# A change to a kernel

A Trainium2 kernel in raw Bass. Each change is traced through the code before it is run; then its result is given, and at the end why.

## The inputs

From the reference program:

~~~python
D_MODEL = 1024
BATCH = 1
SEQ = 256
DEPTH = 1
PLE_DIM = 256
EPS = 1e-6
GLA_HEADS = 4
GLA_DK = D_MODEL // 2 // GLA_HEADS
GLA_DV = D_MODEL // GLA_HEADS
GLA_RANK = 16
GLA_TAU = 16.0
GLA_CHUNK = 64
GLA_QK_W = GLA_HEADS * GLA_DK
GLA_V_W = GLA_HEADS * GLA_DV
ATT_GROUPS = ((128, 1), (512, 4), (2048, 16))
ATT_HEADS_PER_GROUP = 4
ATT_HEAD_DIM = 128
N_ATT_GROUPS = len(ATT_GROUPS)
N_ATT_HEADS = N_ATT_GROUPS * ATT_HEADS_PER_GROUP
ATT_W = ATT_HEADS_PER_GROUP * ATT_HEAD_DIM
ATT_BLOCK = 128
REL_BUCKETS = 32
REL_MAX_DIST = 2048
D_FF = 4 * D_MODEL
NEG_INF = -1e30
SPLIT_SIZES = (GLA_QK_W, GLA_QK_W, GLA_V_W, GLA_V_W, GLA_RANK,
               N_ATT_GROUPS * 3 * ATT_W, 2 * D_MODEL)
IN_COLS = sum(SPLIT_SIZES)
DEPTH_2 = 2
CHUNK = 64
N_MIXERS = 2
N_CONV_LAYERS = (DEPTH_2 + 1) // 2
N_MLA_LAYERS = DEPTH_2 // 2
D_FF_2 = 2816
FFN_RES_WEIGHT = 0.5
CONV_WIDTH = 31
N_HEADS = 8
QK_NOPE = 128
QK_ROPE = 64
V_HEAD = 128
Q_LORA = 512
KV_LORA = 256
Q_BLOCK = 128
def setup_inputs(seed=0):
    out = dict(first_inputs(seed))
    for name, value in second_inputs(seed + 1).items():
        if name != "x":
            out[name + "_2"] = value
    return out
def setup_inputs(seed=0):
    import zlib
    import numpy as np
    out = dict(_drawn_inputs(seed))
    spreads = {}
    factors = {'ln1': 3.483,
     'b_a': 3.555,
     'gla_gn': 7.559,
     'ln2': 3.054,
     'ln3': 54.508,
     'ffn_norm1_2': 5.117,
     'mix_norm_2': 4.343,
     'ffn_norm2_2': 5.973,
     'conv_norm_2': 4.15,
     'mla_q_norm_2': 8.0,
     'mla_kv_norm_2': 8.0,
     'final_norm_2': 8.084}
    for name, (base, spread) in spreads.items():
        noise = np.random.default_rng([zlib.crc32(name.encode()), seed]).standard_normal(out[name].shape)
        drawn = base * np.exp(spread * noise) if base else spread * noise
        out[name] = __import__('jax').numpy.asarray(drawn.astype(out[name].dtype))
    for name, factor in factors.items():
        out[name] = (out[name] * factor).astype(out[name].dtype)
    return out
~~~

## The kernel

This version passes the check below. Parts that the changes do not touch are left out, as marked.

~~~python
from contextlib import ExitStack
import numpy as np
import concourse.bass as bass
from concourse import mybir
F32 = mybir.dt.float32
F32R = mybir.dt.float32r
BF16 = mybir.dt.bfloat16
I32 = mybir.dt.int32
ACT = mybir.ActivationFunctionType
ALU = mybir.AluOpType
AX_X = mybir.AxisListType.X
P = 128
D = 1024
T = 256
NT = T // P
NC = D // P
EPS = 1e-6
W = 256
RING = 8
ROUND_AHEAD = 5
REST_AHEAD = 4
PLE = 256
GLA_H, GLA_DK, GLA_DV, GLA_RANK, GLA_CHUNK = 4, 128, 256, 16, 64
GLA_QK, GLA_V = GLA_H * GLA_DK, GLA_H * GLA_DV
ATT_GROUPS = ((128, 1), (512, 4), (2048, 16))
ATT_G, ATT_H, HD = 3, 4, 128
ATT_W = ATT_H * HD
REL_BUCKETS, REL_MAX_DIST = 32, 2048
NEG = -1e30
FF1, FF2 = 4 * D, 2816
CONV_W = 31
# ... lines 32 to 34 left out
BIAS_N = 384
# ... lines 36 to 39 left out
GAINS = (("ln1", 8), ("ln2", 8), ("ln3", 8), ("gla_gn", 8), ("ln_f", 8), ("ffn_norm1_2", 16),
         ("mix_norm_2", 16), ("ffn_norm2_2", 16), ("conv_norm_2", 8), ("mla_q_norm_2", 4),
         ("mla_kv_norm_2", 2), ("final_norm_2", 8))
GAIN_AT, _n = {}, 0
for _name, _c in GAINS:
    GAIN_AT[_name] = _n
    _n += _c
GAIN_N = _n
COPIES = [(h, q) for h in range(4) for q in range(4)]
COPIES_ACT, COPIES_DVE, COPIES_POOL = COPIES[0:5], COPIES[5:12], COPIES[12:16]
SILENT = ("conv", "ffn1_up0", )
# ... lines 51 to 58 stand in the diff
    out = np.zeros((REL_BUCKETS + 1, ATT_G, BIAS_N), np.float32)
    exact = REL_BUCKETS // 2
    for g, (win, dil) in enumerate(ATT_GROUPS):
        for j in range(BIAS_N):
# ... lines 63 to 84 left out
class Phase:
    def __init__(self, name, src, groups, kns, moving, evac, layout="F", width=W, loop=None):
        self.name, self.src, self.groups, self.kns = name, src, groups, kns
# ... lines 88 to 97 left out
    def halves(self, g):
# ... lines 99 to 101 left out
def program(nc, a, out):
    with ExitStack() as ctx:
        def sb(name, shape, dt=F32):
            return ctx.enter_context(nc.sbuf_tensor(name, shape, dt))
        def sem(name):
            return ctx.enter_context(nc.semaphore(name))
        guard = nc.sbuf_tensor("plain", [P, 64, T], F32)
        plain = guard.__enter__()
# ... lines 110 to 115 left out
        xa = sb("xa", [P, NC, 2, T], F32R)
        x = sb("x", [P, NC, T])
        extra = sb("extra", [P, 12, T])
        val = sb("val", [P, 2, T])
        lohalf = sb("lohalf", [P, 2, 2, T])
        t1 = sb("t1", [P, 2, T])
# ... lines 122 to 127 stand in the diff
        rstd2 = sb("rstd2", [P, T])
        root_tok = sb("root_tok", [P, NT])
        half_tok = sb("half_tok", [P, NT])
        sum_tok = sb("sum_tok", [P, NT, 4])
        rstd_tok = sb("rstd_tok", [P, NT])
        ident = sb("ident", [P, P])
        ones = sb("ones", [P, P])
        tri = sb("tri", [P, P])
        flip = sb("flip", [P, P])
        gain = sb("gain", [P, GAIN_N])
        taps = sb("taps", [P, 2 * P])
        quad = sb("quad", [P, 32])
        ropec = sb("ropec", [P, 1 + P])
        cos = sb("cos", [P, T])
        sin = sb("sin", [P, T])
        consts = sb("consts", [P, 3])
        gain_both = sb("gain_both", [P, NC])
        gain_sq = sb("gain_sq", [P, NC])
        blast = sb("blast", [P, 16])
# ... lines 147 to 150 left out
        wa2 = sbias[0:GLA_RANK + 1, 1, 0:2, :].rearrange("p a b -> p (a b)")
        ha = sbias[0:32, 1, 2, :]
        stat = sb("stat", [P, 24])
        gain_rows = logit[0:GAIN_N, 0:P]
        dw_rows = sbias[:, 0, 0, :]
        relrow = t1[0:REL_BUCKETS + 1, 0, 0:ATT_G * ATT_H]
        onehot = probT[0:REL_BUCKETS + 1, :]
        posi = t1[:, 1, :].bitcast(I32)
        bias_dram = nc.dram_tensor("bias_rows", (ATT_G, ATT_H, BIAS_N), F32, kind="Internal").ap()
        ps = ctx.enter_context(nc.psum_tensor("ps", [P, 2, 2, 512], F32))
        misc = ctx.enter_context(nc.psum_tensor("misc", [P, 4, 512], F32))
        misc_flat = misc[:, :, :].rearrange("p a b -> p (a b)")
        def units(u, n=1):
            return plain[:, u:u + n, :] if u < 64 else extra[:, u - 64:u - 64 + n, :]
        def unit(u):
            return units(u)[:, 0, :]
        def flat(u, n=1):
            return plain[:, u:u + n, :].rearrange("p a b -> p (a b)")
        def bcast(ap, n):
            return ap.unsqueeze(1).to_broadcast([P, n, ap.shape[-1]])
        relout = flat(56, 5)[0:ATT_H, 0:ATT_G * BIAS_N]
        def rows(ap):
            return ap.rearrange("(k p) n -> p k n", p=P)
        def cols(ap, at=0, width=W):
# ... lines 175 to 186 left out
        w_in = a["w_in"][0]
# ... lines 188 to 266 left out
        after = {"w_out": "mlp1", "mlp2": "w_pg", "pw2": "ffn2_up0", "ffn1_down0": "pw1", "ffn2_down0": "ffn1_up1",
                 "ffn1_down1": "mla_a", "w_o": "ffn2_up1"}
# ... lines 269 to 310 left out
        s_rows = sem("s_rows")
        s_setup = sem("s_setup")
# ... lines 313 to 334 left out
        ready = sem("ready")
        gate_in = sem("gate_in")
        gate_out = sem("gate_out")
        new_x = sem("new_x")
        squared = sem("squared")
        summed = sem("summed")
        norm_sum = sem("norm_sum")
        norm_root = sem("norm_root")
# ... lines 343 to 348 stand in the diff
        s_pe = sem("s_pe")
        s_dv = sem("s_dv")
        s_ac = sem("s_ac")
        order = {"pe": {}, "dv": {}, "ac": {}}
        def name_steps(engine, names):
            for n in names:
# ... lines 355 to 372 stand in the diff
        def pe_did(e, n):
            e.wait_ge(s_pe, order["pe"][n])
        def dv_did(e, n):
            e.wait_ge(s_dv, order["dv"][n])
        def ac_did(e, n):
            e.wait_ge(s_ac, order["ac"][n])
        def locate(s):
            return blocks[s]
# ... lines 381 to 400 stand in the diff
                    sp.dma_start(gain_row, a["final_norm_2"].partition_broadcast(P)).then_inc(s_gain_row, 16)
                if s0 >= RING:
                    sp.wait_ge(used, lin(s0 - RING + 1, RING, i))
# ... lines 404 to 409 left out
                for c, n, src in pieces:
                    sp.dma_start(raw[:, s0 % RING, 0:kn, 1, c:c + n], src).then_inc(raw_landed[s0 % RING], 16)
# ... lines 412 to 422 left out
            for h in range(2):
                for t in range(NT):
                    sp.wait_ge(scaled_act if t else scaled_dve, h + 1)
                    sp.dma_start(out[0][t * P:(t + 1) * P, h * D // 2:(h + 1) * D // 2],
                                 out_tok[:, t, h * D // 2:(h + 1) * D // 2]).then_inc(s_out, 16)
            sp.wait_ge(s_out, 16 * 4)
# ... lines 429 to 433 left out
        def _(pe):
            mm = nc.tensor.matmul
            def product_group(p, g, i, per, first):
# ... lines 437 to 440 left out
                for j, kn in enumerate(p.kns):
# ... lines 442 to 444 left out
                    for kk in range(kn):
# ... lines 446 to 450 left out
                        for c in range(p.width // P):
# ... lines 452 to 456 left out
                            if p.halves(g):
                                still, both = (wh, mov) if F else (mh, wboth)
                                mm(o, still, both.rearrange("p h t -> p (h t)"), start=st, stop=False,
                                   skip_group_check=True)
                                still, moves = (wl, mh) if F else (ml, wh)
                                last = mm(o[:, T:2 * T], still, moves, start=False, stop=en, skip_group_check=True)
                            else:
                                terms = [(wh, mh), (wh, ml), (wl, mh)] if F else [(mh, wh), (ml, wh), (mh, wl)]
                                for n, (still, moves) in enumerate(terms):
                                    last = mm(o[:, 0:T], still, moves, start=st and n == 0, stop=en and n == 2,
                                              skip_group_check=True)
# ... lines 468 to 480 left out
            def norm_sum_step(name, width=2, token=False):
# ... lines 482 to 485 left out
                for c in range(2):
                    last = mm(misc[:, 3, 0:T], ones[:, :], acc[:, c, :], start=(c == 0), stop=(c == 1),
                              skip_group_check=True)
                if token:
                    for t in range(NT):
                        for c in range(2):
                            last = mm(misc[:, 3, T + t:T + t + 1], acc[:, c, t * P:(t + 1) * P], ones[:, 0:1],
                                      start=False, stop=(c == 1), skip_group_check=True)
# ... lines 494 to 518 stand in the diff
                    pe.wait_ge(kept, 1)
                    for t in range(NT):
                        last = mm(misc[:, t, :], ha[0:GLA_RANK + 1, t * P:(t + 1) * P], wa2,
                                  start=True, stop=True)
                    last.then_inc(s_pe, 1)
                if k == "cum":
                    dv_did(pe, "log")
                    for h in range(GLA_H):
# ... lines 527 to 530 left out
                    last.then_inc(s_pe, 1)
                if k == "scores":
# ... lines 533 to 538 left out
                    last.then_inc(s_pe, 1)
# ... lines 540 to 543 left out
                    last.then_inc(s_pe, 1)
                if k in ("upd0", "upd2"):
                    ac_did(pe, "ktok")
                    dv_did(pe, "attn")
                    for n in range(2) if k == "upd0" else (2,):
# ... lines 549 to 551 left out
                        for h in range(GLA_H):
                            at = (n % 2) * 1024 + h * GLA_DV
                            last = mm(misc_flat[:, at:at + GLA_DV],
                                      flat(40, 4)[r:r + GLA_CHUNK, (h * NT + t) * P:(h * NT + t + 1) * P],
                                      plain[r:r + GLA_CHUNK, 8 + 2 * h + t, :],
                                      start=True, stop=True, skip_group_check=True)
# ... lines 558 to 583 stand in the diff
                if step == "qk":
                    o0, o1 = logit_banks(ng, par)
                    for g in range(ng):
                        for t, o in ((0, o0[:, g * P:(g + 1) * P]), (1, o1[:, g * T:(g + 1) * T])):
# ... lines 588 to 591 left out
                            if masked:
                                last = mm(o[:, t * P:(t + 1) * P], mask[:, 0, :], mask[:, 1, :], start=False, stop=True,
                                          skip_group_check=True)
                    last.then_inc(s_pe, 1)
                if step == "pT":
# ... lines 597 to 601 left out
                    last.then_inc(s_pe, 1)
                if step == "pv":
                    ac_did(pe, f"{name}.pT")
                    o = misc[:, 3, 0:T] if ng > 1 else ps[:, 0, par % 2, 0:T]
                    for g in range(ng):
                        mm(o[:, 0:P], value(g, 0), p0[:, g * P:(g + 1) * P], start=(g == 0), stop=False,
                           skip_group_check=True)
# ... lines 609 to 613 left out
                    last.then_inc(s_pe, 1)
# ... lines 615 to 635 left out
            def rope_turns():
# ... lines 637 to 642 left out
                mm(misc[:, 2, 0:T], ropec[:, 1:1 + P], plain[:, 6, :], start=True, stop=True).then_inc(s_pe, 1)
            def mla_head(h, step):
# ... lines 645 to 648 left out
                if step == "pv":
                    if h < 2:
                        pe.wait_ge(kept, by["ukv_v"].kept0 + 4)
                    else:
                        pe.wait_ge(ready, by["w_o"].ready + h - 1)
# ... lines 654 to 659 left out
            def tokens_of_x(t):
                if t == 0:
                    pe.wait_ge(new_x, new_x_at["ffn2_up1"] + 4)
                for k in range(NC):
                    last = transpose_to(misc_flat[:, t * D + k * P:t * D + (k + 1) * P], x[:, k, t * P:(t + 1) * P])
                last.then_inc(s_pe, 1)
            for p in phases:
                for groups, turns in p.segments():
# ... lines 668 to 672 left out
                    for g in groups:
# ... lines 674 to 679 left out
                            rope_turns()
                        if g == 0 and p.name in norm_at:
                            norm_sum_step(norm_at[p.name], token=p.name in ("ha", "ffn2_up1"))
                        if p.name == "ffn2_up1" and g in (18, 19):
# ... lines 684 to 689 stand in the diff
                            att_head(g // 2 - 1 if g else 3, "pv")
                        if p.name == "gates":
                            att_head(g // 2, "pT" if g % 2 else "qk")
                        if p.name == "w_pg" and g == 2:
# ... lines 694 to 698 left out
                            last.then_inc(s_pe, 1)
                        if p.name == "w_pg" and g == 3:
# ... lines 701 to 703 left out
                            last.then_inc(s_pe, 1)
# ... lines 705 to 721 left out
        def _(act):
            act_fn = nc.scalar.activation
            mine = [0]
            def step(ins):
                mine[0] += 1
                ins.then_inc(actq, 1)
                act.wait_ge(actq, mine[0])
            sides = [0]
            def settle():
                sides[0] += 1
                act.wait_ge(s_ac, sides[0])
            def round_block(p, g, j, s0, i):
                slot, kn = s0 % RING, p.kns[j]
                act.wait_ge(raw_landed[slot], lin(landed[s0], 16, i))
                nc.scalar.copy(wsplit[:, slot, 0:kn, 0, 0:p.width], raw[:, slot, 0:kn, 1, 0:p.width]
                               ).then_inc(hi_done, 1)
# ... lines 738 to 759 left out
            def square_pair(name, c, src):
                q = pairs[name][0] + c
                if name == "conv":
                    pe_did(act, f"conv{c}")
                else:
                    act.wait_ge(new_x, new_x_at[name] + (0 if name in SILENT else c + 1))
                if q >= 2:
                    act.wait_ge(summed, q - 1)
                if name == "ln_f":
                    for k in range(2):
                        last = act_fn(sq[:, q % 2, k, :], src[:, k, :], ACT.Square,
                                      scale=gain_sq[:, 2 * c + k:2 * c + k + 1])
                    last.then_inc(squared, 1)
                else:
                    act_fn(sq[:, q % 2, :, :], src, ACT.Square).then_inc(squared, 1)
# ... lines 775 to 784 left out
            def evacuate(p, g, i, per):
# ... lines 786 to 788 left out
                if kind == "func":
                    n = p.gate0 + g
                    act.wait_ge(gate_in, n + 1)
                    act_fn(units(p.evac[2] + 2 * g, 2), t1[:, :, :], p.evac[1]).then_inc(gate_out, 1)
# ... lines 793 to 799 left out
                if kind == "out":
                    for t in range(NT):
                        act.wait_ge(new_tok, 2 * g + t + 1)
                        act_fn(sq[:, g % 2, t, :], x_tok[:, t, g * W:(g + 1) * W], ACT.Square,
                               accum_out=sum_tok[:, t, g:g + 1]).then_inc(squared_tok, 1)
                if kind == "keep_sq":
                    square_pair("cq" if g < 2 else "ckv", g % 2, units(2 * g, 2))
            def gla_step(k):
                if k == "z":
                    dv_did(act, "abs")
                    step(act_fn(flat(28, 4), flat(28, 4), ACT.Exp, scale=-1.0))
                    nc.scalar.activation(flat(28, 4), flat(28, 4), ACT.Ln, bias=1.0).then_inc(s_ac, 1)
                    settle()
                if k == "cum":
                    dv_did(act, "b")
                    act_fn(flat(40, 4), flat(36, 4), ACT.Exp)
                    act_fn(flat(44, 4), flat(36, 4), ACT.Exp, scale=-1.0).then_inc(s_ac, 1)
# ... lines 817 to 819 left out
                    act_fn(flat(48, 4), flat(48, 4), ACT.Exp).then_inc(s_ac, 1)
                    settle()
                if k == "scores":
                    pe_did(act, "koutT")
                    dv_did(act, "gla_in")
                    nc.scalar.copy(flat(40, 4), misc_flat[:, 1024:2048]).then_inc(s_ac, 1)
# ... lines 826 to 836 stand in the diff
                l0, l1, p0, p1, st = softmax_places(ng, par)
                if what == "exp":
                    dv_did(act, f"{name}.max")
                    o0, o1 = logit_banks(ng, par) if ng == 1 else (l0, l1)
                    act_fn(l0, o0, ACT.Exp, bias=st[:, 2:3], accum_out=st[:, 4:5])
                    act_fn(l1, o1, ACT.Exp, bias=st[:, 3:4], accum_out=st[:, 5:6]).then_inc(s_ac, 1)
                    settle()
                if what == "pT":
                    pe_did(act, f"{name}.pT")
                    o0, o1 = probT_banks(ng, par)
# ... lines 847 to 861 stand in the diff
                        with act.Fori(0, turns) as i:
                            for g in groups:
                                for j in range(len(p.kns)):
                                    ahead(p, g, j, i)
                                evacuate(p, g, i, len(groups))
                        continue
                    for g in groups:
# ... lines 869 to 872 left out
                        if p.name == "ffn2_up1" and g in (19, 20):
                            t = g - 19
                            pe_did(act, f"xtok{t}")
                            nc.scalar.copy(x_tok[:, t, :], misc_flat[:, t * D:(t + 1) * D]).then_inc(s_ac, 1)
                        if p.name == "w_pg" and g == 0:
                            dv_did(act, "lnf_gain")
                            act_fn(gain_sq[:, :], gain_sq[:, :], ACT.Sqrt, bias=consts[:, 0:1]).then_inc(s_ac, 1)
# ... lines 880 to 884 left out
                        if (p.name == "gates" and g % 2 == 0 and g) or (p.name == "y_gla" and g == 0):
                            attend(f"att{g // 2 - 1 if g else 3}", ATT_G, "pT")
                        if p.name == "pw1" and g in (2, 4, 6):
                            shift_copies(g // 2 - 1)
# ... lines 889 to 894 stand in the diff
                            attend(f"mla{g}", 1, "exp", g)
                        if p.name == "ffn1_up0" and g < 2:
                            for c in (2 * g, 2 * g + 1):
                                square_pair("ffn1_up0", c, x[:, 2 * c:2 * c + 2, :])
                        if p.name == "pw1" and g in (4, 6):
                            square_pair("conv", g // 2 - 2, misc[:, g // 2 - 2, :].rearrange("p (k t) -> p k t", k=2))
                if p.name == "pw1":
# ... lines 902 to 905 left out
                    for i in range(4):
                        dv_did(act, f"convn{i}")
                        for c in (2 * i, 2 * i + 1):
                            at = GAIN_AT["conv_norm_2"] + c
                            last = act_fn(plain[:, c, :], plain[:, c, :], ACT.Silu, scale=gain[:, at:at + 1])
                        last.then_inc(s_ac, 1)
# ... lines 912 to 920 left out
            act_fn(root_tok[:, :], half_tok[:, :], ACT.Sqrt, bias=consts[:, 0:1], scale=1.0 / D).then_inc(s_ac, 1)
            dv_did(act, "out")
            for h in range(2):
                part = out_tok[:, 1, h * D // 2:(h + 1) * D // 2]
                act_fn(part, part, ACT.Copy, scale=rstd_tok[:, 1:2]).then_inc(scaled_act, 1)
        @block.vector
        def _(v):
            vec = nc.vector
            TT, TS, STT = vec.tensor_tensor, vec.tensor_scalar, vec.scalar_tensor_tensor
            mine = [0]
            loop = [None, 0]
            halves = [0, 0]
            def step(ins):
                mine[0] += 1
                ins.then_inc(dve, 1)
                v.wait_ge(dve, lin(mine[0], loop[1], loop[0]))
            def done(name, ins):
                ins.then_inc(s_dv, 1)
                v.wait_ge(s_dv, order["dv"][name])
            def keep(p, g, ins):
                ins.then_inc(kept, 1)
                v.wait_ge(kept, p.kept0 + g + 1)
            def rest_block(p, g, j, s0, i):
                slot, kn = s0 % RING, p.kns[j]
                v.wait_ge(hi_done, lin(s0 + 1, RING, i))
                TT(wsplit[:, slot, 0:kn, 1, 0:p.width], raw[:, slot, 0:kn, 1, 0:p.width],
                   wsplit[:, slot, 0:kn, 0, 0:p.width].bitcast(F32), ALU.subtract).then_inc(lo_done, 1)
            def ahead(p, g, j, i):
                s = p.block(g, j) + REST_AHEAD
                if i is None:
                    if s < len(blocks):
                        rest_block(*locate(s), s, None)
                else:
# ... lines 954 to 966 stand in the diff
            def split(dst, src, n):
                step(vec.tensor_copy(dst[:, :, 0, :], src))
                TT(dst[:, :, 1, :], src, dst[:, :, 0, :].bitcast(F32), ALU.subtract).then_inc(ready, n)
                halves[0] += n
            def norm_step(name, dst=rstd, token=False):
# ... lines 972 to 974 left out
                vec.reciprocal(dst[:, :], root[:, :]).then_inc(norm_read, 1)
                v.wait_ge(norm_read, norms[name] + 1)
            def evacuate(p, g, i, per):
                kind, nch, G = p.evac[0], p.width // P, p.group0 + g
                r2 = bcast(rstd[:, :], nch)
                total = ps[:, G % 2, 0:nch, 0:T]
                def taken():
                    if not p.halves(g):
                        v.sem_inc(val_done, 1)
                if p.halves(g):
                    v.wait_ge(lohalf_done, lin(p.low0 + g + 1, per, i))
                    after_split()
                    TT(val[:, :, :], total, lohalf[:, G % 2, :, :], ALU.add).then_inc(val_done, 1)
# ... lines 988 to 995 left out
                if kind == "keep":
                    r = rstd2 if p.name in ("ukv_nope",) else rstd
                    scale = p.evac[2] if len(p.evac) > 2 else 1.0
# ... lines 999 to 1001 left out
                if kind == "keep_sq":
                    name, c = ("cq" if g < 2 else "ckv"), g % 2
                    TT(units(2 * g, 2), total, r2, ALU.mult).then_inc(new_x, 1)
                    v.wait_ge(new_x, new_x_at[name] + c + 1)
# ... lines 1006 to 1111 left out
            def gla_step(k):
# ... lines 1113 to 1143 left out
                    done("st0", vec.tensor_copy(flat(52, 4), misc_flat[:, 0:1024]))
                if k == "upd2":
                    for n in (1, 2):
                        pe_did(v, f"upd{n}")
                        for h in range(GLA_H):
                            at = (n % 2) * 1024 + h * GLA_DV
                            ins = STT(plain[:, 52 + n * 4 + h, :], plain[:, 48 + n * 4 + h, :],
# ... lines 1151 to 1171 stand in the diff
                        done("og", ins)
            def attend(name, ng, what, dst=None, par=0):
                l0, l1, _, _, st = softmax_places(ng, par)
                if what == "max":
# ... lines 1176 to 1199 left out
            def rope():
                for n in range(2):
# ... lines 1202 to 1206 left out
                    ins = TT(q, q, t1[:, :, :], ALU.add)
                    if n == 0:
                        step(ins)
                done("rope_q", ins)
                pe_did(v, "rope_k")
# ... lines 1212 to 1250 stand in the diff
                    split(parts[:, 18:22, :, :], units(20, 4), 4)
                if p.name == "pw1":
                    v.wait_ge(used, p.block0)
                for groups, turns in p.segments():
# ... lines 1255 to 1270 left out
                    for g in groups:
# ... lines 1272 to 1296 left out
                                attend(f"mla{g}", 1, "max", par=g)
                            if 1 <= g < 3:
                                attend(f"mla{g - 1}", 1, "norm", par=g - 1)
# ... lines 1300 to 1307 stand in the diff
                            if h == 3:
                                split(parts[:, 24:28, :, :], units(60, 4), 4)
                if p.name == "pw1":
# ... lines 1311 to 1333 left out
            for h in range(2):
                part = out_tok[:, 0, h * D // 2:(h + 1) * D // 2]
                TS(part, part, rstd_tok[:, 0:1], None, ALU.mult).then_inc(scaled_dve, 1)
        @block.gpsimd
        def _(pl):
            gp = nc.gpsimd
            mine = [0]
            def step(ins):
                mine[0] += 1
                ins.then_inc(pool, 1)
                pl.wait_ge(pool, mine[0])
# ... lines 1345 to 1350 stand in the diff
            step(gp.memset(relrow[REL_BUCKETS:REL_BUCKETS + 1, :], 1.0))
            step(gp.memset(consts[:, 0:1], EPS))
            for n, value in ((0, 1.0), (1, NEG)):
# ... lines 1354 to 1367 left out
            gp.memset(ones[:, :], 1.0).then_inc(const_ready, 1)
            def shift_copies(n):
# ... lines 1370 to 1375 left out
                pl.wait_ge(copied_pool, n + 1)
# ... lines 1377 to 1381 left out
            for name, (q0, n) in pairs.items():
                if name == "mlp1":
# ... lines 1384 to 1386 left out
                    pl.wait_ge(s_rel, 16)
# ... lines 1388 to 1439 left out
TWO_PI = 6.283185307179586
MAGIC = 12582912.0
PI_A = 6.28125
PI_B = float(np.float32(round((TWO_PI - PI_A) * 2 ** 18) / 2 ** 18))
PI_C = float(np.float32(TWO_PI - PI_A - PI_B))
# ... lines 1445 to 1467 left out
~~~

## The check

Each version is built for the chip and then run in the instruction-level simulator with its race detector on. The run must end, and the outputs must be finite and agree with the reference within bounds. A version can fail by a data race, a semaphore race, a deadlock, NaN or inf, wrong values, a read of memory that it has not written, or a refusal by the build. The simulator fills memory that was never written with NaN and refuses most reads of bytes that still belong to an earlier tile. The race detector takes semaphore waits and drains, with what follows from them, as order. Queue order serves between TensorE's matmuls and transposes, except in the row-tile case below; on another engine it does not order a compute instruction's write after an earlier compute instruction's read, whatever the distance. It also counts as data races, when nothing orders them, two engines on one PSUM bank and 32-partition quadrant, reads included; two matmuls from different row tiles of one tiling mode into one bank and quadrant; and two Pool instructions in which different Q7 cores both read or both write the same 16 partitions, the cores being counted from each operand's start partition. A wait on an engine's compute instruction covers its earlier compute instructions. Most reads of SBUF or PSUM bytes last written under another tensor's name are refused, padding included.

## Change 1, to the kernel above

~~~diff
--- before.py
+++ after.py
@@ -51,8 +51,7 @@
 ATT_AT = {2: (64, 68, 72), 0: (32, 36, 44), 1: (40, 48, 56)}
 GLA_AT = {("gla_k", 0): "z", ("gla_k", 1): "log", ("gla_v", 0): "cum", ("gla_v", 1): "q'", ("gla_v", 2): "kdec",
           ("gla_v", 3): "scores", ("att_q2", 0): "upd0", ("att_q2", 1): "upd2", ("att_k2", 0): "o",
-          ("att_k2", 1): "osq", ("att_v2", 0): "osum", ("att_v2", 1): "r0", ("hr", 0): "r1", ("hr", 1): "r2",
-          ("hr", 2): "r3", ("att_q0", 0): "og0", ("att_q0", 1): "og1"}
+          ("att_k2", 1): "on0", ("att_v2", 0): "on1", ("att_v2", 1): "oT", ("att_q0", 0): "og0", ("att_q0", 1): "og1"}
 WIDE = (["gla_q", "gla_k", "gla_v", "mlp1", "mlp2"] + [f"att_{w}{g}" for w in "qkv" for g in range(3)]
         + [f"ffn{n}_{w}{i}" for n in (1, 2) for w in ("up", "down") for i in range(2)])
 def bias_table():
@@ -122,6 +121,7 @@
         work = sb("work", [P, 5, T])
         t2, gated = work[:, 0:2, :], work[:, 2:4, :]
         sq = sb("sq", [P, 2, 2, T])
+        gained = sb("gained", [P, 2, T])
         acc = sb("acc", [P, 2, T])
         root = sb("root", [P, T])
         rstd = sb("rstd", [P, T])
@@ -343,6 +343,7 @@
         norm_read = sem("norm_read")
         kept = sem("kept")
         const_ready = sem("const_ready")
+        ident_ready = sem("ident_ready")
         dve = sem("dve")
         actq = sem("actq")
         pool = sem("pool")
@@ -355,18 +356,18 @@
                 order[engine][n] = len(order[engine]) + 1
         def heads(*stages):
             return [f"mla{i - late}.{name}" for i in range(MLA_H + 4) for name, late in stages if 0 <= i - late < MLA_H]
-        name_steps("pe", ["gainT", "rel"] + [f"xT{c}" for c in range(4)]
-                   + ["z", "cum", "scores", "koutT", "upd0", "upd1", "upd2", "o", "osum", "att0.qk"]
+        name_steps("pe", ["gainT"] + [f"xT{c}" for c in range(4)]
+                   + ["rel", "z", "cum", "scores", "koutT", "upd0", "upd1", "upd2", "o", "oT", "att0.qk"]
                    + [n for h in range(3) for n in (f"att{h}.pT", f"att{h}.pv", f"att{h + 1}.qk")]
                    + ["att3.pT", "att3.pv", "pT", "tapsT", "conv0", "conv1", "conv2", "conv3", "rope_q0", "rope_q1", "rope_k"]
                    + heads(("qk", 0), ("pT", 2), ("pv", 3)) + ["xtok0", "xtok1"])
-        name_steps("dv", ["gain", "rel", "trig", "setup", "z", "abs", "log", "b", "blast", "gla_in", "attn"]
-                   + ["st0", "st1", "st2", "osq", "og"]
+        name_steps("dv", ["gain", "rel", "z", "abs", "log", "b", "blast", "gla_in", "attn"]
+                   + ["st0", "st1", "st2", "trig", "on0", "on1", "setup", "og"]
                    + [f"att{h}.{s}" for h in range(ATT_H) for s in ("max", "norm", "o")]
                    + ["lnf_gain", "ple_free", "taps", "lnf0", "lnf1", "lnf2", "lnf3", "glu0", "glu1", "glu2", "glu3"] + [f"convn{i}" for i in range(4)]
                    + ["rope_q", "rope_k"]
                    + heads(("max", 0), ("norm", 1)) + ["outsum", "out"])
-        name_steps("ac", ["trig", "log", "expb", "expd", "ktok", "o", "oroot"]
+        name_steps("ac", ["log", "expb", "expd", "ktok", "o", "oroot", "trig"]
                    + [f"att{h}.{s}" for h in range(ATT_H) for s in ("exp", "pT")]
                    + ["lnf_gain"] + ["conv0", "conv1", "conv2", "conv3"] + heads(("exp", 0), ("pT", 2))
                    + ["xtok0", "xtok1", "outroot"])
@@ -381,20 +382,8 @@
         block = ctx.enter_context(nc.Block())
         @block.sync
         def _(sp):
-            at = 0
-            for name, n in GAINS:
-                v = a[name]
-                v = v if len(v.shape) == 1 else v.rearrange("a n -> (a n)")
-                sp.dma_start(gain_rows[at:at + n, :], v.rearrange("(c p) -> c p", p=P)).then_inc(s_rows, 16)
-                at += n
             sp.dma_start(flat(0, 8).rearrange("p (t n) -> p t n", t=NT),
                          a["x"][0].rearrange("(t p) n -> p t n", p=P)).then_inc(s_x, 16)
-            sp.dma_start(ropec[:, :], a["rope_c"]).then_inc(s_setup, 16)
-            sp.dma_start(posi, a["positions_2"][0].partition_broadcast(P)).then_inc(s_setup, 16)
-            sp.dma_start(onehot, a["bias_c"].rearrange("b g j -> b (g j)")).then_inc(s_setup, 16)
-            sp.dma_start(relrow[0:REL_BUCKETS, :], a["rel_bias"]).then_inc(s_setup, 16)
-            sp.dma_start(wa2[0:GLA_RANK, :], a["w_a2"][0]).then_inc(s_setup, 16)
-            sp.dma_start(wa2[GLA_RANK:GLA_RANK + 1, :], a["b_a"]).then_inc(s_setup, 16)
             def load(p, g, j, s0, i, per):
                 if p.name == "w_o" and g == 3 and j == 0:
                     sp.wait_ge(used, by["uq_nope"].block0)
@@ -494,25 +483,25 @@
                 last.then_inc(norm_sum, 1)
             def transpose_to(dst, src, n=P):
                 return nc.tensor.transpose(dst, src, ident[0:n, 0:n])
-            pe.wait_ge(const_ready, 1)
+            pe.wait_ge(ident_ready, 1)
             pe.wait_ge(s_rows, 16 * len(GAINS))
             transpose_to(ps[:, 0, 0, 0:GAIN_N], gain_rows, GAIN_N).then_inc(s_pe, 1)
-            pe.wait_ge(s_setup, 16 * 6)
-            for g in range(ATT_G):
-                last = mm(ps[0:ATT_H, 1, g % 2, 0:BIAS_N] if g < 2 else misc[0:ATT_H, 3, 0:BIAS_N],
-                          relrow[:, g * ATT_H:(g + 1) * ATT_H], onehot[:, g * BIAS_N:(g + 1) * BIAS_N],
-                          start=True, stop=True)
-            last.then_inc(s_pe, 1)
             pe.wait_ge(s_x, 16)
             xrow = flat(0, 8).rearrange("p (t n) -> p t n", t=NT)
             for q in range(4):
-                if q == 3:
-                    dv_did(pe, "rel")
                 for c in range(2):
                     for t in range(NT):
                         k = 2 * q + c
                         last = transpose_to(misc[:, q, c * T + t * P:c * T + (t + 1) * P],
                                             xrow[:, t, k * P:(k + 1) * P])
+                last.then_inc(s_pe, 1)
+            pe.wait_ge(const_ready, 1)
+            def relative_bias():
+                pe.wait_ge(s_setup, 16 * 6)
+                for g in range(ATT_G):
+                    last = mm(misc[0:ATT_H, g, 0:BIAS_N],
+                              relrow[:, g * ATT_H:(g + 1) * ATT_H], onehot[:, g * BIAS_N:(g + 1) * BIAS_N],
+                              start=True, stop=True)
                 last.then_inc(s_pe, 1)
             def gla_step(k):
                 if k == "z":
@@ -558,26 +547,25 @@
                         last.then_inc(s_pe, 1)
                 if k == "o":
                     dv_did(pe, "st2")
+                    for t in range(NT):
+                        for h in range(GLA_H):
+                            at = t * D + h * GLA_DV
+                            mm(misc_flat[:, at:at + GLA_DV], flat(44, 4)[:, (h * NT + t) * P:(h * NT + t + 1) * P],
+                               plain[:, 8 + 2 * h + t, :], start=True, stop=False, skip_group_check=True)
+                            for n in range(max(1, 2 * t), 2 * t + 2):
+                                r = (n % 2) * GLA_CHUNK
+                                last = mm(misc_flat[r:r + GLA_CHUNK, at:at + GLA_DV],
+                                          plain[:, h, n * GLA_CHUNK:(n + 1) * GLA_CHUNK],
+                                          plain[:, 52 + (n - 1) * GLA_H + h, :],
+                                          start=False, stop=True, skip_group_check=True)
+                    last.then_inc(s_pe, 1)
+                if k == "oT":
+                    dv_did(pe, "on1")
                     for h in range(GLA_H):
                         for vh in range(2):
-                            c = 2 * h + vh
-                            o = misc_flat[:, c * T:(c + 1) * T]
                             for t in range(NT):
-                                mm(o[:, t * P:(t + 1) * P], plain[:, 8 + 2 * h + t, vh * P:(vh + 1) * P],
-                                   flat(44, 4)[:, (h * NT + t) * P:(h * NT + t + 1) * P],
-                                   start=(t == 0), stop=False, skip_group_check=True)
-                            for n in range(1, 4):
-                                last = mm(o[:, n * GLA_CHUNK:(n + 1) * GLA_CHUNK],
-                                          plain[:, 52 + (n - 1) * GLA_H + h, vh * P:(vh + 1) * P],
-                                          plain[:, h, n * GLA_CHUNK:(n + 1) * GLA_CHUNK],
-                                          start=False, stop=(n == 3), skip_group_check=True)
-                    last.then_inc(s_pe, 1)
-                if k == "osum":
-                    dv_did(pe, "osq")
-                    for h in range(GLA_H):
-                        for vh in range(2):
-                            last = mm(misc_flat[:, h * T:(h + 1) * T], ones[:, :], plain[:, 2 * h + vh, :],
-                                      start=(vh == 0), stop=(vh == 1), skip_group_check=True)
+                                at = (2 * h + vh) * T + t * P
+                                last = transpose_to(misc_flat[:, at:at + P], unit(24 + 4 * t + h)[:, vh * P:(vh + 1) * P])
                     last.then_inc(s_pe, 1)
             def attend(name, step, ng, qk, value, masked=False, par=0):
                 l0, l1, p0, p1, _ = softmax_places(ng, par)
@@ -684,6 +672,8 @@
                             tokens_of_x(g - 18)
                         if p.name == "ffn1_up0" and g == 18:
                             norm_sum_step("ffn1_up0")
+                        if p.name == "gla_q" and g == 0:
+                            relative_bias()
                         if (p.name, g) in GLA_AT:
                             gla_step(GLA_AT[p.name, g])
                         if (p.name == "gates" and g % 2 == 0 and g) or (p.name == "y_gla" and g == 0):
@@ -826,11 +816,12 @@
                     settle()
                 if k == "o":
                     pe_did(act, "o")
-                    nc.scalar.copy(flat(24, 8), misc_flat[:, :]).then_inc(s_ac, 1)
+                    for n in range(8):
+                        last = act_fn(unit(n), misc_flat[:, n * GLA_DV:(n + 1) * GLA_DV], ACT.Square,
+                                      accum_out=stat[:, n:n + 1])
+                    last.then_inc(s_ac, 1)
                     settle()
-                if k == "osum":
-                    pe_did(act, "osum")
-                    act_fn(flat(8, 4), misc_flat[:, 0:1024], ACT.Sqrt, bias=consts[:, 0:1], scale=1.0 / GLA_DV
+                    act_fn(stat[:, 8:16], stat[:, 0:8], ACT.Sqrt, bias=consts[:, 0:1], scale=1.0 / GLA_DV
                            ).then_inc(s_ac, 1)
                     settle()
             def attend(name, ng, what, par=0):
@@ -847,15 +838,32 @@
                     nc.scalar.copy(p0, o0)
                     nc.scalar.copy(p1, o1).then_inc(s_ac, 1)
                     settle()
-            for s in range(ROUND_AHEAD):
-                round_block(*locate(s), s, None)
+            at = 0
+            for name, n in GAINS:
+                v = a[name]
+                v = v if len(v.shape) == 1 else v.rearrange("a n -> (a n)")
+                act.dma_start(gain_rows[at:at + n, :], v.rearrange("(c p) -> c p", p=P)).then_inc(s_rows, 16)
+                at += n
+            act.dma_start(wa2[0:GLA_RANK, :], a["w_a2"][0]).then_inc(s_setup, 16)
+            act.dma_start(wa2[GLA_RANK:GLA_RANK + 1, :], a["b_a"]).then_inc(s_setup, 16)
+            act.dma_start(relrow[0:REL_BUCKETS, :], a["rel_bias"]).then_inc(s_setup, 16)
+            act.dma_start(onehot, a["bias_c"].rearrange("b g j -> b (g j)")).then_inc(s_setup, 16)
+            act.dma_start(ropec[:, :], a["rope_c"]).then_inc(s_setup, 16)
+            act.dma_start(posi, a["positions_2"][0].partition_broadcast(P)).then_inc(s_setup, 16)
+            for c in range(4):
+                pe_did(act, f"xT{c}")
+                nc.scalar.copy(x[:, 2 * c:2 * c + 2, :], misc[:, c, :].rearrange("p (k t) -> p k t", k=2)
+                               ).then_inc(new_x, 1)
+            for c in range(4):
+                round_block(*locate(c), c, None)
+                square_pair("w_in", c, x[:, 2 * c:2 * c + 2, :])
+            round_block(*locate(4), 4, None)
             act.wait_ge(const_ready, 1)
-            for c in range(4):
-                square_pair("w_in", c, x[:, 2 * c:2 * c + 2, :])
-            dv_did(act, "trig")
-            act_fn(sin[:, :], root[:, :], ACT.Sin, scale=0.5)
-            act_fn(cos[:, :], rstd[:, :], ACT.Sin, scale=-0.5, bias=consts[:, 1:2]).then_inc(s_ac, 1)
-            settle()
+            def angles():
+                dv_did(act, "trig")
+                act_fn(sin[:, :], gained[:, 0, :], ACT.Sin, scale=0.5)
+                act_fn(cos[:, :], gained[:, 1, :], ACT.Sin, scale=-0.5, bias=consts[:, 1:2]).then_inc(s_ac, 1)
+                settle()
             for p in phases:
                 for groups, turns in p.segments():
                     if turns is not None:
@@ -889,6 +897,8 @@
                         evacuate(p, g, None, 0)
                         if (p.name, g) in GLA_AT:
                             gla_step(GLA_AT[p.name, g])
+                        if p.name == "att_k2" and g == 1:
+                            angles()
                         if p.name == "mla_a" and g == 2:
                             norm_step("cq", Q_LORA)
                         if p.name == "ukv_v" and g < 3:
@@ -954,13 +964,11 @@
                     o = g * len(p.kns) + j + REST_AHEAD
                     rest_block(p, o // len(p.kns), o % len(p.kns), s, i)
             def split_gained(dst, src, at, n, gain=gain):
+                after_split()
                 for c in range(n):
-                    ins = TS(dst[:, c, 0, :], src[:, c, :], gain[:, at + c:at + c + 1], None, ALU.mult)
+                    ins = TS(gained[:, c, :], src[:, c, :], gain[:, at + c:at + c + 1], None, ALU.mult)
                 step(ins)
-                for c in range(n):
-                    STT(dst[:, c, 1, :], src[:, c, :], gain[:, at + c:at + c + 1], dst[:, c, 0, :].bitcast(F32),
-                        ALU.mult, ALU.subtract).then_inc(ready, 1)
-                halves[0] += n
+                split(dst, gained[:, :, :], n)
             def after_split():
                 if halves[0]:
                     v.wait_ge(ready, lin(halves[0], halves[1], loop[0]))
@@ -1151,21 +1159,23 @@
                                       blast[:, h * 4 + n:h * 4 + n + 1], misc_flat[:, at:at + GLA_DV],
                                       ALU.mult, ALU.add)
                         done(f"st{n}", ins)
-                if k == "osq":
-                    ac_did(v, "o")
-                    done("osq", TT(flat(0, 8), flat(24, 8), flat(24, 8), ALU.mult))
-                if k in ("r0", "r1", "r2", "r3"):
-                    h = int(k[1])
-                    if h == 0:
+                if k in ("on0", "on1"):
+                    t = int(k[2])
+                    if t == 0:
                         ac_did(v, "oroot")
-                    step(vec.reciprocal(unit(8 + h), unit(8 + h)))
-                    step(TT(units(24 + 2 * h, 2), units(24 + 2 * h, 2), bcast(unit(8 + h), 2), ALU.mult))
+                        step(vec.reciprocal(stat[:, 16:24], stat[:, 8:16]))
+                    for h in range(GLA_H):
+                        n = 4 * t + h
+                        ins = TS(unit(24 + n), misc_flat[:, n * GLA_DV:(n + 1) * GLA_DV], stat[:, 16 + n:17 + n], None,
+                                 ALU.mult)
+                    done(k, ins)
                 if k in ("og0", "og1"):
                     if k == "og0":
                         v.wait_ge(gate_out, by["hr"].gate0 + 4)
+                        pe_did(v, "oT")
                     for c in range(4) if k == "og0" else range(4, NC):
                         at = GAIN_AT["gla_gn"] + c
-                        ins = STT(unit(16 + c), unit(24 + c), gain[:, at:at + 1], unit(16 + c), ALU.mult, ALU.mult)
+                        ins = STT(unit(16 + c), misc_flat[:, c * T:(c + 1) * T], gain[:, at:at + 1], unit(16 + c), ALU.mult, ALU.mult)
                     if k == "og0":
                         step(ins)
                     else:
@@ -1212,39 +1222,40 @@
                 step(TT(t1[:, 0, :], misc[:, 2, 0:T], sin[:, :], ALU.mult))
                 step(TT(plain[:, 6, :], plain[:, 6, :], cos[:, :], ALU.mult))
                 done("rope_k", TT(plain[:, 6, :], plain[:, 6, :], t1[:, 0, :], ALU.add))
-            v.wait_ge(const_ready, 1)
             pe_did(v, "gainT")
             done("gain", vec.tensor_copy(gain[:, :], ps[:, 0, 0, 0:GAIN_N]))
-            pe_did(v, "rel")
-            vec.tensor_copy(relout[:, 0:BIAS_N], ps[0:ATT_H, 1, 0, 0:BIAS_N])
-            vec.tensor_copy(relout[:, BIAS_N:2 * BIAS_N], ps[0:ATT_H, 1, 1, 0:BIAS_N])
-            done("rel", vec.tensor_copy(relout[:, 2 * BIAS_N:3 * BIAS_N], misc[0:ATT_H, 3, 0:BIAS_N]))
             for c in range(4):
-                pe_did(v, f"xT{c}")
-                vec.tensor_copy(x[:, 2 * c:2 * c + 2, :], misc[:, c, :].rearrange("p (k t) -> p k t", k=2)
-                                ).then_inc(new_x, 1)
                 v.wait_ge(new_x, c + 1)
-                split_gained(xa[:, 2 * c:2 * c + 2, :, :], x[:, 2 * c:2 * c + 2, :], GAIN_AT["ln1"] + 2 * c, 2)
-                if c == 0:
-                    for s in range(3):
+                split_gained(xa[:, 2 * c:2 * c + 2, :, :], x[:, 2 * c:2 * c + 2, :],
+                             GAIN_AT["ln1"] + 2 * c, 2)
+                if c == 1:
+                    for s in range(2):
                         rest_block(*locate(s), s, None)
-            for s in range(3, REST_AHEAD):
+            for s in range(2, REST_AHEAD):
                 rest_block(*locate(s), s, None)
-            ang, turn = val[:, 0, :], val[:, 1, :]
-            v.wait_ge(s_setup, 16 * 6)
-            step(vec.tensor_copy(ang, posi))
-            step(TS(ang, ang, ropec[:, 0:1], None, ALU.mult))
-            step(TS(turn, ang, 1.0 / TWO_PI, MAGIC, ALU.mult, ALU.add))
-            step(TS(turn, turn, MAGIC, None, ALU.subtract))
-            step(STT(ang, turn, -PI_A, ang, ALU.mult, ALU.add))
-            step(STT(ang, turn, -PI_B, ang, ALU.mult, ALU.add))
-            step(STT(root[:, :], turn, -PI_C, ang, ALU.mult, ALU.add))
-            done("trig", STT(rstd[:, :], root[:, :], -1.0, root[:, :], ALU.mult, ALU.max))
-            ac_did(v, "trig")
-            step(STT(turn, sin[:, :], 2.0, cos[:, :], ALU.mult, ALU.mult))
-            step(TT(ang, sin[:, :], sin[:, :], ALU.mult))
-            step(TS(cos[:, :], ang, -2.0, 1.0, ALU.mult, ALU.add))
-            done("setup", vec.tensor_copy(sin[:, :], turn))
+            def relative_bias():
+                pe_did(v, "rel")
+                for g in range(ATT_G):
+                    ins = vec.tensor_copy(relout[:, g * BIAS_N:(g + 1) * BIAS_N], misc[0:ATT_H, g, 0:BIAS_N])
+                done("rel", ins)
+            def angles():
+                ang, turn = val[:, 0, :], val[:, 1, :]
+                v.wait_ge(s_setup, 16 * 6)
+                step(vec.tensor_copy(ang, posi))
+                step(TS(ang, ang, ropec[:, 0:1], None, ALU.mult))
+                step(TS(turn, ang, 1.0 / TWO_PI, MAGIC, ALU.mult, ALU.add))
+                step(TS(turn, turn, MAGIC, None, ALU.subtract))
+                step(STT(ang, turn, -PI_A, ang, ALU.mult, ALU.add))
+                step(STT(ang, turn, -PI_B, ang, ALU.mult, ALU.add))
+                step(STT(gained[:, 0, :], turn, -PI_C, ang, ALU.mult, ALU.add))
+                done("trig", STT(gained[:, 1, :], gained[:, 0, :], -1.0, gained[:, 0, :], ALU.mult, ALU.max))
+            def sine_and_cosine():
+                ang, turn = val[:, 0, :], val[:, 1, :]
+                ac_did(v, "trig")
+                step(STT(turn, sin[:, :], 2.0, cos[:, :], ALU.mult, ALU.mult))
+                step(TT(ang, sin[:, :], sin[:, :], ALU.mult))
+                step(TS(cos[:, :], ang, -2.0, 1.0, ALU.mult, ALU.add))
+                done("setup", vec.tensor_copy(sin[:, :], turn))
             for p in phases:
                 if p.name == "y_gla":
                     split(parts[:, 12:16, :, :], units(16, 4), 4)
@@ -1300,8 +1311,14 @@
                         evacuate(p, g, None, 0)
                         if p.name == "ukv_nope" and g == 1:
                             rope()
+                        if p.name == "gla_q" and g == 0:
+                            relative_bias()
                         if (p.name, g) in GLA_AT:
                             gla_step(GLA_AT[p.name, g])
+                        if p.name == "att_k2" and g == 0:
+                            angles()
+                        if p.name == "att_v2" and g == 0:
+                            sine_and_cosine()
                         if (p.name == "gates" and g % 2 == 0 and g) or (p.name == "y_gla" and g == 0):
                             h = g // 2 - 1 if g else 3
                             attend(f"att{h}", ATT_G, "o", plain[:, 60 + h, :])
@@ -1345,6 +1362,7 @@
             step(gp.memset(ident[:, :], 0.0))
             step(gp.affine_select(out=ident[:, :], in_=ident[:, :], compare_op=ALU.not_equal, fill=1.0, base=0,
                                   pattern=[[-1, P]], channel_multiplier=1))
+            pl.sem_inc(ident_ready, 1)
             step(gp.memset(flip[:, :], 0.0))
             step(gp.affine_select(out=flip[:, :], in_=flip[:, :], compare_op=ALU.not_equal, fill=1.0,
                                   base=1 - P, pattern=[[1, P]], channel_multiplier=1))
~~~

### Trace

1. Hunks in order.
   - GLA_AT: "osq/osum/r0..r3" go; "on0", "on1", "oT" come.
   - `gained` [P,2,T] and the semaphore `ident_ready` are added.
   - Step lists: PE "rel" moves behind xT3, "osum" becomes "oT". DVE "trig", "setup" move late, "on0/on1" replace "osq". ACT "trig" goes behind "oroot".
   - SP loses the gain, rope, position, onehot, relrow and wa2 loads; ACT issues them.
   - PE: the start waits `ident_ready`; the bias product becomes `relative_bias()` into misc banks 0 to 2, called at gla_q g=0.
   - PE "o" is token-major; "oT" transposes back; "osum" goes.
   - ACT: Square with accum_out into `stat`, root in `stat[:, 8:16]`; x copies move here; `angles()` at att_k2 g=1.
   - DVE: `split_gained` goes through `gained`; "on" scales; "og" reads PSUM; `relative_bias`, `angles`, `sine_and_cosine` move into the phases; the first `const_ready` wait goes.
   - Pool: `pl.sem_inc(ident_ready, 1)`.

2. Step numbers. Does each name rank equal the program order? DVE: gla_q 0 "rel"; gla_k/gla_v steps; st0 to st2; att_k2 0 "trig"; att_k2 1 "on0"; att_v2 0 "on1", then "setup"; att_q0 1 "og". This is the list. ACT: att_k2 0 "o", "oroot"; att_k2 1 "trig". PE: gainT, xT0..3, rel, z, ..., o, oT, att0.qk. All match.

3. Startup. `ident_ready` rises after the `step` on affine_select, so ident has landed. PE still waits `const_ready` before `relative_bias` reads row 32 of `relrow`, and `s_setup` 96 there covers six ACT DMAs, wa2 included for the later "z". ACT waits xT{c}, copies misc bank c and increments `new_x`; DVE waits c+1 = 1..4. `square_pair` waits the same counts. DVE's later `new_x` increments come after its wait for 4, so no mixed count appears. `hi_done` still goes 0..4 in order, and the third square needs only the sum of the first. This closes.

4. `split_gained`. First trip: `halves[0]` is 0, no wait; two TS into `gained`, `step` waits the second, which covers the first. `split` copies the rounded half, waits, subtracts, adds n=2 to `ready`. The next trip's `after_split` waits 2 before overwriting `gained`. The total increment stays n. Closed for n = 2; callers elsewhere are left out.

5. "o" by hand. at = t*1024 + h*256; the main product is K=128, M=128, N=256 with start=True. n: t=0 gives 1 (r=64); t=1 gives 2 (r=0), 3 (r=64). Token 64n lies in tile t at row r, so rows agree. Two heads share a bank, and h=1's start clears the whole bank's bits only after h=0 has finished all its additions. The Trainium skill's PSUM page says only bits, not data, are cleared, so h=0's sums remain. Output start partition 64 is a legal column tile. Right values.

6. Normalisation. ACT waits "o", squares bank slices n*256 into units 0..7, whose q' was consumed by "o"; sums go to stat 0..7, then Sqrt after `settle`. DVE waits "oroot", reciprocal into 16..23, `step`, then TS with column 16+n, n=4t+h, which matches at. Units 24..31 receive the result. "oT" waits "on1" before writing misc; dst (2h+vh)*256 + t*128 is the feature-major chunk c=2h+vh. "og0" waits "oT"; one PSUM input per STT. Closed.

7. Angles. `posi` is t1[:,1,:]; the printed writer of t1 before use would be a gate evacuation, and hr comes after att_v2 in the old GLA_AT order. `gained` is used for sin and cos inputs, and DVE waits "trig" before reading sin. Other t1 users in left-out lines cannot be judged.

8. `relative_bias` placement. Old: banks ps 1 and misc 3, with `dv_did(pe, "rel")` on PE before reusing misc 3. That wait is removed. New: PE writes `misc[0:ATT_H, g, 0:BIAS_N]`, g=0,1,2, at gla_q g=0; DVE copies those banks after `evacuate` of gla_q 0 and finishes with "rel". Who writes misc banks 0 and 1 next? PE's "z" at gla_k g=0: `mm(misc[:, t, :], ...)`, t=0,1, start=True, over all partitions. Does "z" wait for "rel"? Its first line is `pe.wait_ge(kept, 1)`; the first keep is ha's, which DVE raises before gla_q 0. There is no `dv_did(pe, "rel")`.

9. Could products between order it? ps has two halves by `G % 2`. With ha G=0, gla_q 0 G=1, gla_q 1 G=2, gla_k 0 G=3, reusing the buffer for G=3 needs gla_q 0's reading, G=1, to be done. `val_done` is raised inside `evacuate`, on the TT or in `taken`, and DVE calls `relative_bias()` after `evacuate` returns. So the count that frees G=3 precedes the three copies. The exact product wait is left out, but double buffering asks no more.

10. Could `lo_done` order it? `rest_block` runs REST_AHEAD=4 blocks ahead. If a wide group has two blocks, gla_k 0's last block is handled at gla_q 0's last block, again before `evacuate` and "rel". With one block per group it is earlier still. `ready` covers xa, finished in the prologue. Thus none of the visible chains places the DVE reads before the PE writes: same banks 0 and 1, quadrant 0. The later `dv_did(pe, "log")` at "cum" comes after "z". The skill's PSUM page asks for a semaphore guard by bank and quadrant.

11. Other order checks, briefly. `relative_bias` over the ACT reads of misc 0..2: products need `ready`, which DVE raises after `new_x` 4. att0.qk after og: later keeps on DVE follow og in order and cover it. The added 2 KiB of `gained` cannot be summed from the printed lines.

12. Forecast: the arithmetic and step counts appear right. The open fault is the lost guard on misc banks 0 and 1 between DVE's "rel" copies and PE's "z", an unordered access on every schedule unless a left-out product wait reaches past "rel". A data race is expected.

Verdict before the run: it fails with a data race (chance of passing: 33 in 100).

### Result

The version failed with a data race.

~~~text
PsumBankConflict: PSUM bank conflict (core 0): PE WRITE(misc) and the earlier DVE READ(misc) both use PSUM bank 4, partitions 0-31, and nothing orders them: the earlier instruction is DVE instruction #31 and engine PE is only synchronized with DVE instructions through #29.
Prior Instruction I-12146 : DVE TensorCopy wait:S[s_pe]>=6 out=[dt.float32@plain_set+14336:[[16384, 4], [1, 384]]] in=[dt.float32@misc_set:[[2048, 4], [1, 384]]] 
Current Instruction I-1384 :  PE Matmult wait:S[kept]>=1 out=[dt.float32@misc_set:[[2048, 128], [1, 512]]] in=[dt.float32@sbias_set+768:[[1536, 17], [1, 512]], dt.float32@sbias_set+1280:[[1536, 17], [1, 128]]] start_tensor_calc=True stop_tensor_calc=True tile_size=(32, 128) tile_position=(0, 0) 
~~~

## Trying a fix

Steps 8 to 10 found it. Bank 4 is misc bank 0: DVE #31 is the g=0 "rel" copy, its s_pe>=6 being PE's "rel", and I-1384 is the "z" matmul, waiting only for kept>=1. "z" needs the removed wait for DVE's "rel".

~~~diff
--- before.py
+++ after.py
@@ -507,4 +507,5 @@
                 if k == "z":
                     pe.wait_ge(kept, 1)
+                    dv_did(pe, "rel")
                     for t in range(NT):
                         last = mm(misc[:, t, :], ha[0:GLA_RANK + 1, t * P:(t + 1) * P], wa2,
~~~

DVE raises s_dv for "rel" after its last copy of misc, so the wait in "z" orders all three banks before PE writes bank 0 or 1. DVE reaches "rel" using only PE work issued before "z", so no cycle appears. The remaining risk is a second fault in left-out lines: the posi row of t1, the bias rows in units 56 to 60 that st1 and st2 overwrite, or the token-major "o". The single restored guard makes passing more likely than not. Chance of passing: 64 in 100.

The patched version passed the check.

The pass confirms the missing wait and bears out none of the risks that the forecast guessed from left-out lines; the patched version was not run on a chip. The patch cures the fault: "z" now starts behind the last "rel" copy. It gives up the overlap of those copies with "z" and with what PE issues after it, and it keeps every part of the change. The one hunk was tested alone, and the printed code shows no second place to mend.

## Why change 1 failed

The change dropped `if q == 3: dv_did(pe, "rel")`. In the passing kernel that wait stood before every later PE product, and the copies read `ps` and `misc` bank 3, neither of which "z" writes.

The rule is the check's. The Trainium skill's PSUM page agrees: a TensorE write and a VectorE read on one bank and quadrant at once raise `PSUM_COLLISION`, and the read can return wrong data on a chip.

The trace in hindsight. Steps 8 to 10 decided it, and the one run of the patched version bears them out.

Step 6 is false in "units 0..7, whose q' was consumed by "o"": the printed "o" reads `plain[:, h, ...]` for h = 0..3, so it takes q' from units 0 to 3 only.

Steps 9 and 10 rested on left-out lines for product waits and block order. Step 8's "the first keep is ha's" did too.

The patched version's pass settles, for the simulator, the open doubts over `gained`'s space (step 11) and `t1` (step 7).

To carry over. When a product and its evacuation move to other PSUM banks, or a wait between them and later work is removed, find the next access by another engine to each bank and quadrant that the evacuation reads. Check that a wait on that access, or an earlier one on its engine, reaches past the last read, directly or through other waits.
